# A change to a kernel

A Trainium2 kernel in Tile. Each change is traced through the code before it is run; then its result is given, and at the end why.

## The inputs

From the reference program:

~~~python
D_MODEL = 1024
BATCH = 1
SEQ = 2048
DEPTH = 1
DEC_BATCH = 8
DEC_SEQ = 4
PAST_LEN = 8192
PAGE_SIZE = 128
HEAD_DIM = 64
N_HEADS = 8
N_KV_HEADS = 2
GROUP = N_HEADS // N_KV_HEADS
ATTN_DIM = N_HEADS * HEAD_DIM
KV_DIM = N_KV_HEADS * HEAD_DIM
WINDOW = 128
BLOCK = WINDOW
ROPE_THETA = 500000.0
ROPE_DIM = HEAD_DIM // 4
CONV_DIM = D_MODEL // 2
CONV_WIDTH = 31
FFN_DIM = -(-8 * D_MODEL // (3 * 256)) * 256
RMS_EPS = 1e-6
LN_EPS = 1e-5
NEG_INF = -1e30
IN_SIZES = (ATTN_DIM, KV_DIM, KV_DIM, CONV_DIM, CONV_DIM, D_MODEL, D_MODEL)
IN_COLS = sum(IN_SIZES)
IN_SPLITS = tuple(int(s) for s in np.cumsum(IN_SIZES)[:-1])
kernel_name = "hybrid_conformer_conv_swa_sink_decoder_step"
_first_inputs = setup_inputs
_narrow_inputs = setup_inputs
~~~

The reference program's inputs, by name, type and shape:

~~~text
x_prompt: float32 [1, 2048, 1024]
x_sample: float32 [8, 4, 1024]
state_k_win: float32 [1, 8, 128, 2, 64]
state_v_win: float32 [1, 8, 128, 2, 64]
state_conv: float32 [1, 8, 30, 512]
c_prompt: float32 [1, 1024]
c_sample: float32 [8, 1024]
norm1_g: float32 [1, 1024]
norm2_g: float32 [1, 1024]
w_ada: float32 [1, 1024, 6144]
b_ada: float32 [1, 6144]
w_in: float32 [1, 1024, 3840]
sinks: float32 [1, 8]
w_attn_o: float32 [1, 512, 1024]
conv_w: float32 [1, 31, 512]
conv_b: float32 [1, 512]
conv_ln_g: float32 [1, 512]
conv_ln_b: float32 [1, 512]
w_conv_o: float32 [1, 512, 1024]
w_out: float32 [1, 1024, 1024]
w_ffn_in: float32 [1, 1024, 5632]
w_ffn_out: float32 [1, 2816, 1024]
final_norm_g: float32 [1024]
~~~

## The kernel

This version passes the check below. Parts that the changes do not touch are left out, as marked.

~~~python
from functools import partial
from contextlib import ExitStack
import numpy as np
import concourse.bass as bass
import concourse.tile as tile
from concourse import mybir
from concourse._compat import with_exitstack
F32 = mybir.dt.float32
F32R = mybir.dt.float32r
AF = mybir.ActivationFunctionType
ALU = mybir.AluOpType
AX = mybir.AxisListType
D = 1024
# ... lines 14 to 23 left out
KD = D // 128
# ... lines 25 to 30 left out
GROUPS = [
    dict(t0=0, w=1024, chunks=[(0, 512), (512, 512)], out=[(0, 336), (336, 336), (672, 352)]),
    dict(t0=1024, w=1056, chunks=[(0, 352), (352, 352), (704, 352)], out=[(0, 352), (352, 352), (704, 352)]),
]
PASSES = [
# ... lines 36 to 105 left out
class Builder:
    def __init__(self, ctx, tc, a, o):
# ... lines 108 to 110 left out
        P = bass.MemoryType.PSUM
        self.big = ctx.enter_context(tc.tile_pool(name="big", bufs=30))
        self.tmpp = ctx.enter_context(tc.tile_pool(name="tmpp", bufs=11))
        self.wrp = ctx.enter_context(tc.tile_pool(name="wrp", bufs=2))
# ... lines 115 to 117 left out
        self.pmm = ctx.enter_context(tc.tile_pool(name="pmm", bufs=4, space=P))
        self.pss = ctx.enter_context(tc.tile_pool(name="pss", bufs=2, space=P))
        self.ptt = ctx.enter_context(tc.tile_pool(name="ptt", bufs=2, space=P))
        self.xT_d = [[self.dram(f"xT{g}_{f}", (128, GROUPS[g]["w"])) for f in range(KD)] for g in range(2)]
        self.x2_d = {(g, c): self.dram(f"x2s{g}{c}", (KD, 128, 352)) for g, c in ((0, 2), (1, 1), (1, 2))}
        self.gate_d = [[self.dram(f"gate{g}_{m}", (128, GROUPS[g]["w"])) for m in range(16)] for g in range(2)]
        self.tasks = []
        self.soon = []
        self.task_t = 0.0
        self.task_dt = 4200
# ... lines 128 to 131 left out
        self.room = self.banks = 0
# ... lines 133 to 135 left out
    def slot(self, name, w=SLOT, dt=F32):
        return self.big.tile([128, w], dt, tag="s", name=name)
    def tmp(self, name, w=512, dt=F32):
        return self.tmpp.tile([128, w], dt, tag="tmp", name=name)
    def mm(self):
        return self.pmm.tile([128, 512], F32, tag="mm", name="mm")
    def ps(self):
        return self.pss.tile([128, 512], F32, tag="ps", name="ps")
    def pt(self):
        return self.ptt.tile([128, 512], F32, tag="pt", name="pt")
    def bank(self):
        self.banks += 1
        return self.mm() if self.banks % 3 else self.pt()
    def add_unit(self, key, fill):
        self.plan.append((key, fill, None))
    def add_parts(self, keys, fills):
        st = {}
        for j, key in enumerate(keys):
            self.plan.append((key, fills[j] if j < len(fills) else None, (st, j)))
    def w_dma(self):
# ... lines 156 to 158 left out
        if fill is not None:
            if i < self.n_boot:
                raw = self.slot("wr0", 1024)
            else:
                src = self.raw_from(i)
                raw = self.slot("wr", 1024) if src == "slot" else self.wrp.tile([128, 1024], F32, tag="wr", name="wr")
                self.raw_live[src] += 1
                self.room -= src == "slot"
# ... lines 167 to 174 left out
    def raw_from(self, i):
        key, _, part = self.plan[i]
        if self.raw_live["wr"] < 2:
            return "wr"
        spare = self.raw_extra and self.room > 0 and not self.raw_live["slot"]
        return "slot" if spare and (part is not None or key[0] == "fo") else None
    def raw_free(self, i):
        src = self.raw_src.pop(i)
        self.raw_live[src] -= 1
        self.room += src == "slot"
# ... lines 185 to 201 left out
    def w_conv(self):
        i = len(self.units)
        raw = self.raws[i]
        key, _, part = self.plan[i]
# ... lines 206 to 267 left out
        live = set(self.pair_of[self.done:])
# ... lines 269 to 279 left out
    def w_done(self, n=1):
        self.done += n
        self.w_prefetch()
    def build_plan(self):
# ... lines 284 to 325 left out
        order = self.in_order(0)
        for q, keys in ((2, []), (0, order[:2]), (3, order[2:3]), (1, order[3:4])):
            for u in range(4):
                self.add_unit(("ada", q, u), ada(q, u))
            for key in keys:
                add_in(key)
        self.n_boot = len(self.plan)
        self.boot_ada = {i for i, (key, *_) in enumerate(self.plan) if key[0] == "ada"}
# ... lines 334 to 338 left out
        for g in range(2):
            for n, key in enumerate(self.in_order(g)):
# ... lines 341 to 375 left out
        return out + [("G1", KF - 2), ("G1", KF - 1), ("G2", KF // 2 - 2), ("G2", KF // 2 - 1)]
    def step(self, gens, i=0):
        try:
            return next(gens[i])
        except StopIteration:
            gens.pop(i)
            return 1
    def pump(self, slack=1400, lag=3500):
        if self.tasks and self.T.t >= self.task_t:
            self.task_t = max(self.task_t, self.T.t - 3000) + self.task_dt
            self.step(self.tasks)
        self.V.t = max(self.V.t, self.T.t - lag)
        self.w_prefetch()
        i = 0
        while i < len(self.soon):
            if self.step(self.soon, i) is None:
                i += 1
        i = 0
        while i < len(self.bg) and self.V.t < self.T.t + slack:
            if self.step(self.bg, i) is None:
                i += 1
    def drain(self):
        while self.tasks or self.bg:
            if self.tasks:
                self.step(self.tasks)
            i = 0
            while i < len(self.bg):
                if self.step(self.bg, i) is None:
                    i += 1
        self.V.t = self.T.t
    def run(self, gen):
        for _ in gen:
            pass
    def gemm(self, ps, cw, terms, hi_first=False, mid=False):
        n = len(terms)
        mms = []
        for wh, wl, xh, xl in terms:
            mms += [(0, wh, xh), (1, wh, xl), (0, wl, xh)]
        if hi_first:
            mms.sort(key=lambda t: t[0])
        for i, (_, w, x) in enumerate(mms):
            self.T.matmul(ps[:, :cw], w, x, start=(i == 0), stop=(i == 3 * n - 1))
            if mid and i == 3 * n // 2 - 1:
                self.pump()
    def gemm_tile(self, unit, act, c0, cw, nk=8, mo=0, hi_first=False, mid=False):
        wh = unit[0].rearrange("p (k m) -> p k m", k=nk)
        wl = unit[1].rearrange("p (k m) -> p k m", k=nk)
        ps = self.mm()
        s = slice(mo * 128, mo * 128 + 128)
        self.gemm(ps, cw, [(wh[:, k, s], wl[:, k, s], act[k][0][:, c0:c0 + cw], act[k][1][:, c0:c0 + cw]) for k in range(nk)],
                  hi_first, mid)
        return ps
    def gemm_group(self, keys, act, g, evac, hi_first=False, ready=None, chunks=None):
        units = [self.w_next(k) for k in keys]
        evs = [evac(k) for k in keys]
        chunks = chunks or GROUPS[g]["chunks"]
        for n, (c0, cw) in enumerate(chunks):
            while ready is not None and ready() < c0 + cw:
                self.step(self.bg)
            for u, ev in zip(units, evs):
                ps = self.gemm_tile(u, act, c0, cw, hi_first=hi_first)
                ev(ps, c0, cw)
                self.pump()
                if n == len(chunks) - 1:
                    self.w_done()
    def sample_cols(self, g, c0, cw):
        if g == 1 and c0 + cw == GROUPS[1]["w"]:
            return cw - NS, True
        return cw, False
    def bview(self, ap):
        return ap.rearrange("p (b t) -> p b t", t=S_LEN)
    def bvec(self, m, f):
        return m[:, f, 1:9].unsqueeze(2).to_broadcast([128, NB_S, S_LEN])
    def params_load(self):
        nc, a = self.nc, self.a
        crow = self.crow = self.slot("crow", 1024)
        nc.sync.dma_start(out=crow[0:1], in_=a["c_prompt"])
        nc.sync.dma_start(out=crow[1:9], in_=a["c_sample"])
        self.ident = self.const.tile([128, 128], F32, name="ident")
        nc.sync.dma_start(out=self.ident, in_=a["ident"])
    def params(self):
        nc, c, crow = self.nc, self.const, self.crow
        self.crow = None
        self.ones = c.tile([128, 128], F32, name="ones")
        self.V.memset(self.ones, 1.0)
        self.mean_d = c.tile([128, 1], F32, name="mean_d")
        self.V.memset(self.mean_d, 1.0 / D)
        self.mean_c = c.tile([128, 1], F32, name="mean_c")
        self.V.memset(self.mean_c, 1.0 / CD)
        self.mhalf = c.tile([128, 1], F32, name="mhalf")
        self.V.memset(self.mhalf, -0.5)
        self.rv = c.tile([128, 6, 3], F32, name="rv")
        self.V.memset(self.rv, 1.0)
        self.uh = c.tile([128, KC, CW - 1], F32, name="uh")
        self.V.memset(self.uh, 0.0)
        ps = self.pt()
        for k in range(KD):
            self.T.transpose(ps[:, k * 9:k * 9 + 9], crow[:9, k * 128:k * 128 + 128], self.ident[:9, :9])
        cT = self.cT = c.tile([128, KD, 18], F32, name="cT")
        self.V.memset(cT, 0.0)
        nc.scalar.activation(out=cT[:, :, :9], in_=ps[:, :72].rearrange("p (k b) -> p k b", b=9), func=AF.Silu)
        self.cs2 = c.tile([128, KD, 18], F32R, name="cs2")
        self.V.tensor_copy(self.cs2[:, :, :9], cT[:, :, :9])
        self.V.tensor_tensor(out=self.cs2[:, :, 9:], in0=cT[:, :, :9], in1=self.cs2[:, :, :9].bitcast(F32), op=ALU.subtract)
        self.mods = {n: c.tile([128, KD, 9], F32, name=f"mod_{n}") for n in self.MODN}
    def vec_load(self):
        nc, a, c = self.nc, self.a, self.const
        rows = self.vrows = self.slot("vrows", 128)
        r0 = 0
        self.vec = c.tile([128, 76], F32, name="vec")
        self.voff = {}
        for name, n in VROWS:
            nc.sync.dma_start(out=rows[r0:r0 + n], in_=a[name].rearrange("o (n p) -> (o n) p", p=128))
            self.voff[name] = r0
            r0 += n
    def vec_turn(self):
        r0 = sum(n for _, n in VROWS)
        rows, self.vrows = self.vrows, None
        ps = self.pt()
        self.T.transpose(ps[:, :r0], rows[:r0, :], self.ident[:r0, :r0])
        self.V.tensor_copy(self.vec, ps[:, :r0])
    def params2(self):
        nc, a, c = self.nc, self.a, self.const
        self.cw = c.tile([128, KC, CW], F32, name="cw")
        wr = self.slot("cwr", CD)
        nc.sync.dma_start(out=wr[:CW], in_=a["conv_w"][0])
        ps = self.pt()
# ... lines 503 to 531 left out
    def ada_unit(self, q, u):
# ... lines 533 to 535 left out
        if u == 0:
            self.ada_flush()
            self.ada_ps = self.mm()
        ps = self.ada_ps
# ... lines 540 to 547 left out
        self.w_done()
# ... lines 549 to 553 left out
        def tail():
            pt = ps
            for i in range(4):
                self.T.transpose(pt[:, i * 18:i * 18 + 18], row[:18, i * 128:i * 128 + 128], self.ident[:18, :18])
            n, f0 = self.MODN[q // 2], (q % 2) * 4
            dst = self.mods[n][:, f0:f0 + 4]
            p3 = pt[:, :72].rearrange("p (f b) -> p f b", f=4)
# ... lines 561 to 583 left out
    def x_cols(self, g, c0, w):
        if c0 >= 1024:
            return self.a["x_sample"].rearrange("b t d -> (b t) d")[c0 - 1024:c0 - 1024 + w]
        t0 = GROUPS[g]["t0"] + c0
# ... lines 588 to 595 left out
    def x_block(self, g, c0, cw, tiles, ss, keep, squares=True, act=False):
        nc = self.nc
        nf = min(KD, 512 // cw)
        for n, f0 in enumerate(range(0, KD, nf)):
            ps = self.mm() if squares is None and n % 4 > 1 else self.pt()
# ... lines 601 to 618 left out
    def x_squares(self, tiles, ss, vector=False):
# ... lines 620 to 627 left out
    def x_spill(self, g, c0, cw, keep):
        for f in range(KD):
# ... lines 630 to 635 left out
    def x_second(self):
        ss = self.ss1
        blocks = [(i * 256, 256) for i in range(4)] + [(1024, NS)]
        tiles = self.x_load(1, *blocks[0])
        yield None
        for i, (c0, cw) in enumerate(blocks):
# ... lines 642 to 645 left out
    def diag(self, r, t0, toks):
        dg = self.tmp("dg")
        full = sum(1 for _, w in toks if w == 128)
# ... lines 649 to 658 left out
    def diag_bcast(self, dg, toks):
        ps = self.ps()
        full = sum(1 for _, w in toks if w == 128)
# ... lines 662 to 699 left out
    def h_chunk(self, g, keep, rb, c0, cw, fs=range(KD)):
# ... lines 701 to 715 left out
    def h_second(self):
        rbs = []
        self.x_order = [(f, c0, cw) for c0, cw in GROUPS[1]["chunks"] for f in range(KD)]
        self.xs = []
        self.x_fetch(0)
        for c0, cw in GROUPS[1]["chunks"]:
# ... lines 722 to 728 left out
        for i, (c0, cw) in enumerate(GROUPS[1]["chunks"]):
            for _ in range(2):
# ... lines 731 to 738 left out
        for i, (c0, cw) in enumerate(GROUPS[1]["chunks"]):
            yield from self.h_chunk(1, None, rbs[i], c0, cw)
            rbs[i] = None
            self.h_ready = c0 + cw
    def in_evac(self, key):
        nc = self.nc
        kind, g, i = key
        W = GROUPS[g]["w"]
        if kind == "gb":
            sg = self.sg = self.slot("sg")
            def evac(ps, c0, cw):
                nc.scalar.activation(out=sg[:, c0:c0 + cw], in_=ps[:, :cw], func=AF.Sigmoid)
        elif kind == "ga":
            sg = self.sg
            u = self.u[i] = self.slot(f"u{i}", CW - 1 + 1024)
            self.V.tensor_copy(u[:, :CW - 1], self.uh[:, i])
            def evac(ps, c0, cw):
                pw, smp = self.sample_cols(g, c0, cw)
                self.V.tensor_tensor(out=u[:, CW - 1 + c0:CW - 1 + c0 + pw], in0=ps[:, :pw], in1=sg[:, c0:c0 + pw], op=ALU.mult)
                if smp:
                    self.V.tensor_tensor(out=self.us[:, i], in0=ps[:, pw:cw], in1=sg[:, c0 + pw:c0 + cw], op=ALU.mult)
        elif kind in "kvq":
            if kind == "k":
                self.cs = [self.slot("cosT"), self.slot("sinT")]
                t0 = GROUPS[g]["t0"]
                for s in range(2):
                    nc.sync.dma_start(out=self.cs[s][:, :W], in_=self.a["cs"][s][:, t0:t0 + W])
                self.sw = [self.slot(f"sw{s}") for s in range(2)]
                for s in self.sw:
                    nc.gpsimd.memset(s, 0.0)
                if g == 1:
                    nc.scalar.activation(out=self.kg[:, :128], in_=self.kg[:, 1024:1152], func=AF.Copy)
                dst = self.kg[:, 128:128 + W]
            elif kind == "v":
                dst = self.vT = self.slot("vT")
            else:
                dst = self.slot(f"q{i}")
                self.q.append(dst)
            def evac(ps, c0, cw):
                nc.scalar.activation(out=dst[:, c0:c0 + cw], in_=ps[:, :cw], func=AF.Copy)
        else:
            def evac(ps, c0, cw):
                st = self.tmp("gst")
                nc.scalar.activation(out=st[:, :cw], in_=ps[:, :cw], func=AF.Copy)
                nc.scalar.dma_start(out=self.gate_d[g][i][:, c0:c0 + cw], in_=st[:, :cw])
        return evac
    def in_done(self, key):
        nc = self.nc
        kind, g, i = key
        W = GROUPS[g]["w"]
        if kind == "ga":
            self.u_ready[i] = True
            self.V.tensor_copy(self.uh[:, i], self.u[i][:, 1024:1024 + CW - 1])
            if i == 0:
                self.bg.append(self.conv_gen(g))
        elif kind == "k":
            self.rope(self.kg[:, 128:128 + W], self.sw[0], W)
        elif kind == "q":
            then = (lambda: self.tasks.append(self.attn_gen(g))) if i == 3 else None
            self.rope(self.q[i][:, :W], self.sw[(i + 1) % 2], W, then)
            if i == 3:
                self.cs = self.sw = None
    def mixer_in(self, g, skip=0):
        order = self.in_order(g)[skip:]
        if g == 1:
            self.boot_state()
            self.tasks += self.finals
            self.task_dt = 4000
            self.gemm_group(order[:3], self.h, g, self.in_evac, True, lambda: self.h_ready)
            for key in order[:3]:
                self.in_done(key)
            order = order[3:]
        for key in order:
            if key[0] == "k":
                while self.tasks:
                    self.step(self.tasks)
                self.gf = None
                self.task_dt = 4200
            self.gemm_group([key], self.h, g, self.in_evac)
            self.in_done(key)
            if key == ("gate", g, 14):
                self.gate_start(g)
            self.ada_next()
        self.h = None
    def boot_state(self):
        self.q = []
        self.u = [None] * KC
        self.u_ready = [False] * KC
    def rope(self, x, sw, W, then=None):
        nc = self.nc
        cos, sin = self.cs
        for b in (0, 64):
            nc.scalar.dma_start(out=sw[b:b + 8, :W], in_=x[b + 8:b + 16])
            nc.scalar.dma_start(out=sw[b + 8:b + 16, :W], in_=x[b:b + 8])
        nc.gpsimd.tensor_tensor(out=sw[:80, :W], in0=sw[:80, :W], in1=sin[:80, :W], op=ALU.mult)
        def rest():
            yield None
            self.V.tensor_tensor(out=x[:80], in0=x[:80], in1=cos[:80, :W], op=ALU.mult)
            yield None
            self.V.tensor_tensor(out=x[:80], in0=x[:80], in1=sw[:80, :W], op=ALU.add)
            if then is not None:
                yield None
                then()
        self.soon.append(rest())
    def hist_raws(self):
        raws = [self.tmp("hraw") for _ in range(2)]
        for r in range(2):
            self.nc.sync.dma_start(out=raws[r][:120], in_=self.a["state_conv"][0, r * 4:r * 4 + 4].rearrange("b t c -> (b t) c"))
        return raws
    def hist_load(self, raws):
        hist = [self.slot(f"hist{i}", 2 * NB_S * 34).rearrange("p (i b t) -> p i b t", i=2, b=NB_S) for i in range(2)]
        def fill():
            for r in range(2):
                ps = self.pt()
                for i in range(KC):
                    self.T.transpose(ps[:, i * 120:i * 120 + 120], raws[r][:120, i * 128:i * 128 + 128], self.ident[:120, :120])
                for i in range(KC):
                    self.V.tensor_copy(hist[i // 2][:, i % 2, r * 4:r * 4 + 4, :CW - 1],
                                       ps[:, i * 120:i * 120 + 120].rearrange("p (b t) -> p b t", t=CW - 1))
                raws[r] = None
                yield None
# ... lines 860 to 862 left out
    def conv_state_out(self):
        nc, o = self.nc, self.o
        ps = self.pt()
# ... lines 866 to 870 left out
        ps = self.pt()
# ... lines 872 to 878 left out
    def conv_gen(self, g):
        nc, G = self.nc, GROUPS[g]
        W, chunks = G["w"], G["chunks"]
# ... lines 882 to 894 left out
        waiting = list(range(KC))
# ... lines 896 to 935 left out
        for c0, cw in chunks:
# ... lines 937 to 950 left out
        for c0, cw in chunks:
# ... lines 952 to 965 left out
    def rstd_bcast(self, g, sm, c0, cw, ones, eps):
# ... lines 967 to 969 left out
        ps = self.ps()
# ... lines 971 to 973 left out
        for t, (c, w) in enumerate(toks):
            self.T.matmul(ps[:w, t:t + 1], sm[:, c:c + w], ones, start=True, stop=True)
        full = sum(1 for _, w in toks if w == 128)
# ... lines 977 to 990 left out
    def v_block(self, g, n, i):
        nc = self.nc
        ps = self.pt()
# ... lines 994 to 1002 left out
        src = self.kg[:, (n + 1) * 128:(n + 2) * 128]
        c0 = (bi + 1) % 2 * 128
# ... lines 1005 to 1017 left out
    def attn_scores(self, qs, kv, mask):
# ... lines 1019 to 1022 left out
        P = []
        for j in range(4):
            ps = self.ps() if j < 2 else self.mm()
# ... lines 1026 to 1028 left out
            for n, keys in enumerate((self.kh, self.kl)):
                self.T.matmul(ps[:, :256 + KPAD], qs[:, j], keys[:, kv], start=(n == 0), stop=(n == 1))
# ... lines 1031 to 1047 left out
    def attn_transpose(self, st):
        nc = self.nc
        out = []
        for s in range(2):
            ps = self.pt()
# ... lines 1053 to 1059 left out
    def attn_pv(self, bi, kv, pt, parts):
        nc = self.nc
        o = self.mm()
        for s, (hi, lo) in enumerate(pt):
# ... lines 1064 to 1069 left out
    def attn_gen(self, g):
        nc = self.nc
        if g == 1:
            ps = self.pt()
# ... lines 1074 to 1128 left out
        W = GROUPS[g]["w"]
# ... lines 1130 to 1135 left out
    def sample_attn(self):
# ... lines 1137 to 1144 left out
        for half in range(2):
            ps = self.pt()
# ... lines 1147 to 1154 left out
        for c0, cw in ((0, 512), (512, 512), (1024, NS)):
            masks.append(self.tmp("smask"))
            nc.sync.dma_start(out=masks[-1][:, :cw], in_=a["smask"][:, c0:c0 + cw])
        for name, src in (("k", self.kg[:, 1152:1184]), ("v", self.vT[:, 1024:1056])):
            ps = self.pt()
# ... lines 1160 to 1168 left out
        acc = self.mm()
        for kv in range(2):
# ... lines 1171 to 1173 left out
            for i, (c0, cw) in enumerate(((0, 512), (512, 512), (1024, NS))):
# ... lines 1175 to 1194 left out
            for part in range(3):
# ... lines 1196 to 1206 left out
                ps = self.pt()
# ... lines 1208 to 1225 left out
    def split(self, src, W, name, eng=None):
# ... lines 1227 to 1231 left out
    def gate_start(self, g):
        self.gate_order = [(m, c0, cw) for m in range(16) for c0, cw in GROUPS[g]["out"]]
# ... lines 1234 to 1248 left out
    def mixer_out(self, g):
        nc, G = self.nc, GROUPS[g]
        W, chunks = G["w"], G["out"]
# ... lines 1252 to 1255 left out
        for m in range(8):
# ... lines 1257 to 1260 left out
            for c0, cw in chunks:
                gt = self.gate_next(g)
                ps = self.gemm_tile(wu, av, c0, cw, nk=4, mo=m % 2)
                self.V.tensor_tensor(out=t[:, c0:c0 + cw], in0=ps[:, :cw], in1=gt, op=ALU.mult)
                self.pump()
            if m % 2:
                self.w_done()
                self.ada_next()
        av = self.av = None
        self.drain()
        cv = self.cv
        mv = []
        for m in range(8):
            if m % 2 == 0:
                wu = self.w_next(("co", g, m // 2))
            hi, lo = self.slot("mh", dt=F32R), self.slot("ml", dt=F32R)
            mv.append((hi, lo))
            for c0, cw in chunks:
                t = self.gate_next(g)
                ps = self.gemm_tile(wu, cv, c0, cw, nk=4, mo=m % 2)
                s = slice(c0, c0 + cw)
                self.V.tensor_tensor(out=t, in0=ps[:, :cw], in1=t, op=ALU.mult)
                self.V.tensor_tensor(out=t, in0=t, in1=t2[m][:, s], op=ALU.add)
                nc.scalar.activation(out=hi[:, s], in_=t, func=AF.Copy)
                self.flush_low()
                self.low = partial(self.V.tensor_tensor, out=lo[:, s], in0=t, in1=hi[:, s].bitcast(F32), op=ALU.subtract)
                self.pump()
            t2[m] = None
            if m % 2:
                self.w_done()
                self.ada_next()
        self.flush_low()
        t = cv = self.cv = None
        self.sq = self.slot("sq")
        x2c = [self.pieces(3) for _ in chunks]
        xl = [[t[:, :cw] for t, _ in x2c[ci][:KD]] for ci, (_, cw) in enumerate(chunks)]
        def xload(m, part):
            if m < KD:
                for ci in part:
                    c0, cw = chunks[ci]
                    nc.sync.dma_start(out=xl[ci][m], in_=self.xT_d[g][m][:, c0:c0 + cw])
        def wo_evac(key, part):
            m = key[2]
            xload(m + 2, part)
            def evac(ps, c0, cw):
                s = slice(c0, c0 + cw)
                ci = chunks.index((c0, cw))
                x = xl[ci][m]
                self.residual(ps, x, "G1", m, cw, self.sample_cols(g, c0, cw)[1])
                if m == 0:
                    nc.scalar.activation(out=self.sq[:, s], in_=x, func=AF.Square)
                else:
                    q = self.tmp("sqt")
# ... lines 1314 to 1320 stand in the diff
            self.rl += [t[:, c0:c0 + cw] for hl in mv for t in hl]
            if (g, ci) in ((0, 2), (1, 1)):
                self.fl += x2c[ci]
            else:
                if (g, ci) == (1, 2):
                    self.x2_load((0, 2), x2c[ci])
                else:
                    self.x2_of[g, ci] = xl[ci]
                self.fl.append((x2c[ci][8][0], None))
            if not self.f_open:
                self.f_drop(self.fl)
            x2c[ci] = xl[ci] = None
            self.bg.insert(0, self.rv_gen(g, ci))
        xload(0, (0, 1))
        xload(1, (0, 1))
        for m in range(5):
            self.gemm_group([("wo", g, m)], mv, g, partial(wo_evac, part=(0, 1)), hi_first=(m == 0), chunks=chunks[:2])
            self.ada_next()
        self.ada_flush()
        keys = [("wo", g, m) for m in (5, 6, 7)]
        units = [self.w_next(k) for k in keys]
        evs = [wo_evac(k, (0, 1)) for k in keys]
        self.room, self.fl, self.rl, self.al = 4, [], [], []
        self.build_next(g)
        for ci in (0, 1):
            for u, ev in zip(units, evs):
                ps = self.gemm_tile(u, mv, *chunks[ci])
                if ci == 1:
                    self.w_done()
                ev(ps, *chunks[ci])
                self.pump()
            chunk_done(ci)
            if ci == 0:
                xload(0, (2,))
                xload(1, (2,))
        units = u = evs = ev = None
# ... lines 1357 to 1364 stand in the diff
        mv = xl = x2c = None
    def residual(self, ps, xs, Gn, m, cw, smp):
        pw = cw - NS if smp else cw
        self.V.scalar_tensor_tensor(out=xs[:, :pw], in0=ps[:, :pw], scalar=self.mods[Gn][:, m, 0:1], in1=xs[:, :pw], op0=ALU.mult, op1=ALU.add)
        if smp:
            t = self.small.tile([128, NS], F32, tag="rs", name="rs")
            self.V.tensor_tensor(out=self.bview(t), in0=self.bview(ps[:, pw:cw]), in1=self.bvec(self.mods[Gn], m), op=ALU.mult)
            self.V.tensor_tensor(out=xs[:, pw:cw], in0=xs[:, pw:cw], in1=t, op=ALU.add)
    def pieces(self, n, dt=F32):
        out = []
        for _ in range(n):
            t, used = self.slot("third", dt=dt), [3]
            out += [(t[:, i * 352:i * 352 + 352], used) for i in range(3)]
        return out
    def f_take(self):
        if not self.fl and self.room > 0:
            self.room -= 1
            self.fl = self.pieces(1)
        return self.fl.pop(0) if self.fl else None
    def f_drop(self, vals):
        for _, used in vals:
            if used is not None:
                used[0] -= 1
                self.room += used[0] == 0
        vals.clear()
    def r_take(self, cw):
        if len(self.rl) < 2 and self.room > 0:
            self.room -= 1
            self.r_new += 1
            self.rl += [t for t, _ in self.pieces(1, F32R)]
        return [self.rl.pop(0)[:, :cw] for _ in range(2)] if len(self.rl) > 1 else None
    def act_piece(self, cw):
        if not self.al and self.room + self.raw_live["slot"] > self.reserve:
            self.room -= 1
            self.a_new += 1
            self.al = [t for t, _ in self.pieces(1, F32R)]
        if self.al:
            return self.al.pop(0)[:, :cw], True
        return self.tmp("act", dt=F32R)[:, :cw], False
    def rv_gen(self, g, ci):
        c0, cw = GROUPS[g]["out"][ci]
        toks = self.tok_tiles(g, 0, cw)
# ... lines 1407 to 1413 stand in the diff
        w = toks[-1][1]
        self.V.tensor_scalar(out=vs[:, :n - 1], in0=ps[:, :n - 1], scalar1=RMS_EPS, scalar2=None, op0=ALU.add)
        self.V.tensor_scalar(out=vs[:w, n - 1:n], in0=ps[:w, n - 1:n], scalar1=RMS_EPS, scalar2=None, op0=ALU.add)
        ps = None
        self.nc.gpsimd.tensor_tensor(out=vs[:, :n], in0=vs[:, :n], in1=self.mhalf.to_broadcast([128, n]), op=ALU.pow)
        for _ in range(2):
            yield None
        self.rv_done.add((g, ci))
        if c0 + cw == GROUPS[g]["w"]:
            self.sq = None
            self.room += 1
        yield 0
    def f_rows(self, src):
        cw = GROUPS[src[0]]["out"][src[1]][1]
        while src not in self.rv_done:
# ... lines 1429 to 1435 stand in the diff
        cw = t.shape[1]
        smp = src == (1, 2)
        pw = cw - NS if smp else cw
        A, B = self.mods["A2"], self.mods["B2"]
        self.V.scalar_tensor_tensor(out=t[:, :pw], in0=x[:, :pw], scalar=A[:, f, 0:1], in1=rb[:, :pw], op0=ALU.mult, op1=ALU.mult)
        if smp:
            ts = self.bview(t[:, pw:])
            self.V.tensor_tensor(out=t[:, pw:], in0=x[:, pw:], in1=rb[:, pw:cw], op=ALU.mult)
            self.V.tensor_tensor(out=ts, in0=ts, in1=self.bvec(A, f), op=ALU.mult)
            self.V.tensor_tensor(out=ts, in0=ts, in1=self.bvec(B, f), op=ALU.add)
        self.nc.scalar.activation(out=t[:, :pw], in_=t[:, :pw], func=AF.Identity, bias=B[:, f, 0:1])
    def f_ahead(self):
        nc, V = self.nc, self.V
        sa, sb = PASSES[2]["src"]
        yield from self.f_rows(sa)
        ra = self.f_rb
        yield 0
        yield from self.f_rows(sb)
        rb = self.f_rb
        self.f_rb = None
        s0, s1, s2 = (self.kg[:, i * 352:i * 352 + 352] for i in range(3))
        s3 = self.mask[:, :352]
        hi, lo = (t.rearrange("p a b -> p (a b)")[:, :352] for t in (self.kh, self.kl))
        def load(t, src, f):
            nc.sync.dma_start(out=t, in_=self.x2_d[src][f])
        def out(name, k, v):
            nc.scalar.activation(out=hi, in_=v, func=AF.Copy)
            nc.gpsimd.tensor_tensor(out=lo, in0=v, in1=hi.bitcast(F32), op=ALU.subtract)
            yield 0
            for t, d in zip((hi, lo), self.op_d[name][k]):
                nc.sync.dma_start(out=d, in_=t.bitcast(F32))
            yield 0
        def minus(o, x, y):
            V.tensor_tensor(out=o, in0=x, in1=y, op=ALU.subtract)
        for k in range(4):
            load(s0, sa, k)
            load(s1, sb, k)
            load(s2, sb, k + 4)
            load(s3, sa, k + 4)
            yield 0
            self.f_value(s0, s0, sa, k, ra)
            yield from out("p1", k, s0)
            self.f_value(s1, s1, sb, k, rb)
            minus(s0, s1, s0)
            yield from out("p5", k, s0)
            self.f_value(s2, s2, sb, k + 4, rb)
            minus(s1, s2, s1)
            yield from out("p7", k, s1)
            yield from out("p3", k, s2)
            minus(s0, s2, s0)
            yield from out("p6", k, s0)
            self.f_value(s3, s3, sa, k + 4, ra)
            yield from out("p2", k, s3)
            minus(s3, s3, s0)
            yield from out("p4", k, s3)
    def f_reload(self):
        for name in PRODUCTS:
            self.h2[name] = []
            for k in range(4):
                while True:
                    hl = self.r_take(352)
                    if hl:
                        break
                    yield None
                for t, d in zip(hl, self.op_d[name][k]):
                    self.nc.sync.dma_start(out=t.bitcast(F32), in_=d)
                self.h2[name].append(tuple(hl))
                hl = t = None
                if k % 2:
                    yield 0
            self.h2_n += 1
        self.raw_extra = True
        self.rl = []
    def x2_fetch(self, n=1):
        while self.x2_order and len(self.xs) < 3 + n:
            src, f = self.x2_order.pop(0)
            t = self.tmp("xx")
            self.nc.scalar.dma_start(out=t[:, :352], in_=self.x2_d[src][f])
            self.xs.append(t[:, :352])
        return self.xs.pop(0) if n else None
    def f_split(self, name, vals, eng):
        for v, _ in vals:
            yield from self.f_half(name, v, eng)
        self.h2_n += 1
    def f_half(self, name, v, eng):
        while True:
            hl = self.r_take(v.shape[1])
            if hl:
                break
            yield None
        hi, lo = hl
        self.nc.scalar.activation(out=hi, in_=v, func=AF.Copy)
        eng.tensor_tensor(out=lo, in0=v, in1=hi.bitcast(F32), op=ALU.subtract)
        self.h2.setdefault(name, []).append((hi, lo))
        hl = hi = lo = None
        yield 0
    def build_next(self, p):
        self.h2, self.h2_n, self.r_new, self.a_new, self.f_open = {}, 0, 0, 0, True
        self.reserve = 7 if p == 2 else 1
        self.raw_extra = False
        self.x2_order = [((0, 2), f) for f in range(KD)] if p == 1 else []
        self.xs = []
        self.x2_fetch(0)
        self.bg.append(self.f_reload() if p == 2 else self.f_build(p))
    def f_build(self, p):
        V, Q = self.V, self.nc.gpsimd
        cw = PASSES[p]["cw"]
        def piece():
            while True:
                t = self.f_take()
                if t:
                    return t[0][:, :cw], t[1]
                yield None
        def minus(out, x, y):
            V.tensor_tensor(out=out, in0=x, in1=y, op=ALU.subtract)
        sa, sb = PASSES[p]["src"]
        yield from self.f_rows(sa)
        rb = self.f_rb
        a, b2 = [], []
        for f in range(KD):
            a.append((yield from piece()))
            self.f_value(a[f][0], self.x2_fetch() if p == 1 else self.x2_of[sa][f], sa, f, rb)
            yield 0
        self.f_rb = rb = None
        yield from self.f_split("p1", a[:4], V)
        yield from self.f_split("p2", a[4:], Q)
        yield from self.f_rows(sb)
        rb = self.f_rb
        for k in range(4):
            b1, t2 = self.tmp("b1")[:, :cw], self.tmp("t2")[:, :cw]
            b2.append((yield from piece()))
            self.f_value(b1, self.x2_of[sb][k], sb, k, rb)
            self.f_value(b2[k][0], self.x2_of[sb][k + 4], sb, k + 4, rb)
            yield 0
            minus(a[k][0], b1, a[k][0])
            minus(b1, b2[k][0], b1)
            minus(t2, b2[k][0], a[k][0])
            minus(a[k + 4][0], a[k + 4][0], t2)
            yield 0
            yield from self.f_half("p6", t2, V)
            yield from self.f_half("p7", b1, Q)
            b1 = t2 = None
        self.f_rb = rb = None
        self.h2_n += 2
        self.f_drop(self.fl)
        self.f_open = False
        t1, a = a[:4], a[4:]
        yield from self.f_split("p5", t1, V)
        self.f_drop(t1)
        yield from self.f_split("p3", b2, Q)
        self.f_drop(b2)
        yield from self.f_split("p4", a, V)
# ... lines 1588 to 1590 left out
    def f_product(self, ps, name, p, f):
# ... lines 1592 to 1601 left out
        cw = PASSES[p]["cw"]
# ... lines 1603 to 1609 left out
        self.w_done()
        if f == KF - 1:
            ops = self.h2.pop(name)
            if name == PRODUCTS[-1]:
                ops = xh = xl = None
                self.room += 16 * (p < 2) + self.r_new
    def f_gate(self, p, f):
        nc, V, cw = self.nc, self.V, PASSES[p]["cw"]
# ... lines 1618 to 1623 left out
        tmp = lambda name: self.tmp(name)[:, :cw]
# ... lines 1625 to 1637 left out
        ps = product("p5")
        add(ub, ps, u3)
        add(u2, ps, u2)
        ps = None
# ... lines 1642 to 1648 left out
            V.tensor_tensor(out=u, in0=u, in1=g, op=ALU.mult)
            hi, lo = self.act_piece(cw), self.act_piece(cw)
            nc.scalar.activation(out=hi[0], in_=u, func=AF.Copy)
            nc.gpsimd.tensor_tensor(out=lo[0], in0=u, in1=hi[0].bitcast(F32), op=ALU.subtract)
            out.append((hi, lo))
        self.act[f] = out
        self.pump()
    def f_down(self, p, pair, last):
        P = PASSES[p]
        cw = P["cw"]
        fs = (2 * pair, 2 * pair + 1)
        def part(w, e, j):
            g, ci = P["src"][e]
            for i in range(4):
                m = j * 4 + i
                ps = self.bank()
                s = [slice(c + i * 128, c + i * 128 + 128) for c in (0, 512)]
                self.gemm(ps, cw, [(w[0][:, c], w[1][:, c], *(t for t, _ in self.act[f][e])) for f, c in zip(fs, s)])
                self.residual(ps, self.x2_of[g, ci][m], "G2", m, cw, (g, ci) == (1, 2))
                self.pump(*((500, 1500) if last and p == 2 else ()))
        if last and p == 2:
            w = [self.w_next(("fo", p, pair, j)) for j in range(2)]
            for e in (1, 0):
                for j in range(2):
                    part(w[j], e, j)
                self.tasks.append(self.final(p, e, self.x2_of.pop(P["src"][e])))
            self.w_done(2)
        else:
            for j in range(2):
                w = self.w_next(("fo", p, pair, j))
                for e in range(2):
                    part(w, e, j)
                self.w_done()
            if last:
                for e in range(2):
                    (self.finals if p == 0 else self.tasks).append(self.final(p, e, self.x2_of.pop(P["src"][e])))
        for f in fs:
            for hl in self.act.pop(f):
                self.al += [t for t, kept in hl if kept]
    def ffn(self, p):
        nc = self.nc
        self.act = {}
        order = self.ffn_order()
        for step, key in enumerate(order):
            last = step == len(order) - 1
            if key[0] == "G1":
                if p == 1 and key[1] == 1:
                    self.task_dt = 5500
                    self.tasks.append(self.f_ahead())
# ... lines 1698 to 1707 stand in the diff
                if p == 0:
                    self.h, self.h_ready, self.h2_free = [None] * KD, 0, True
                    self.bg.append(self.h_second())
                elif p == 1:
                    while self.tasks:
                        self.step(self.tasks)
                    self.room -= 1
# ... lines 1715 to 1721 stand in the diff
            self.f_down(p, key[1], last)
        self.al = []
        if p == 0:
# ... lines 1725 to 1730 stand in the diff
        for m, t in enumerate(self.x2_of[src]):
            self.nc.sync.dma_start(out=t, in_=self.x2_d[src][m])
    def final(self, p, e, x2):
        nc = self.nc
# ... lines 1735 to 1759 stand in the diff
            self.fin = None
    def final_out(self, p, t, w, ps, ss, ys, last):
        nc = self.nc
        ysam = self.o["y_sample"].rearrange("b t d -> (b t) d")
        for i in range(2):
            y, s = ys[i], slice(i * 512, i * 512 + 512)
            if p < 2 or i == 0 and not last:
                nc.scalar.activation(out=y[:w], in_=ps[i][:w], func=AF.Copy, scale=ss[:w, 0:1])
                nc.gpsimd.tensor_tensor(out=y[:w], in0=y[:w], in1=self.gf[:w, s], op=ALU.mult)
            else:
                self.V.scalar_tensor_tensor(out=y[:w], in0=ps[i][:w], scalar=ss[:w, 0:1], in1=self.gf[:w, s], op0=ALU.mult, op1=ALU.mult)
            k = min(w, T - t)
            if k > 0:
                nc.sync.dma_start(out=self.o["y_prompt"][0, t:t + k, s], in_=y[:k])
            if k < w:
                k = max(k, 0)
                nc.sync.dma_start(out=ysam[t + k - T:t + w - T, s], in_=y[k:w])
    def boot(self):
        nc = self.nc
        (c0, cw), (c1, _) = GROUPS[0]["chunks"]
        order = self.in_order(0)[:4]
        self.booting = True
        self.params_load()
        self.raw_to(4)
        x0 = self.x_load(0, c0, cw)
        self.vec_load()
        self.raw_to(11)
        self.params()
        self.conv_to(4)
        for u in range(4):
            self.ada_unit(2, u)
        def halves():
            pair = [self.slot(f"xT{f}", 1024) for f in range(KD // 2)]
            return [p[:, e:e + 512] for p in pair for e in (0, 512)]
        keep = halves()
        ss0 = self.const.tile([128, 2, 9], F32, name="ss0")
        self.ss1 = self.const.tile([128, 2, 9], F32, name="ss1")
        self.V.memset(self.ss1, 1.0)
        self.x_squares(x0, ss0, True)
        self.run(self.x_block(0, c0, cw, x0, ss0, keep, None))
        x0 = None
        self.vec_turn()
        self.ada_flush()
        self.x_rstd(ss0, 0, 4)
        toks = self.tok_tiles(0, c0, cw)
        dg = self.diag(ss0[:, 0], 0, toks)
        self.conv_to(8)
        self.ada_unit(0, 0)
        self.ada_unit(0, 1)
# ... lines 1809 to 1814 left out
        self.h = [None] * KD
        self.boot_state()
        wu = [self.w_next(order[i]) for i in range(2)]
        pss = [self.mm() for _ in range(2)]
# ... lines 1819 to 1833 left out
        wu.append(self.w_next(order[2]))
# ... lines 1835 to 1837 left out
        pss.append(self.mm())
# ... lines 1839 to 1842 left out
        wu.append(self.w_next(order[3]))
# ... lines 1844 to 1856 left out
        evs = [self.in_evac(k) for k in order]
# ... lines 1858 to 1867 left out
        pss.append(self.mm())
# ... lines 1869 to 1882 left out
        pss = [self.mm() for _ in range(2)]
        for k in range(8):
            part(k, c1, (0, 1))
        for i, key in enumerate(order):
            ps = pss[i] if i < 2 else self.gemm_tile(wu[i], self.h, c1, cw)
            evs[i](ps, c1, cw)
            self.w_done()
# ... lines 1890 to 1892 left out
    def program(self):
# ... lines 1894 to 1897 left out
        self.x2_of, self.rv_done = {}, set()
        self.boot()
        for g in range(2):
# ... lines 1901 to 1904 left out
            if g == 0:
                while self.h_ready == 0:
# ... lines 1907 to 1923 left out
def kernel(**inputs):
# ... lines 1925 to 1942 left out
    return tuple(r.results[0][f"out_{name}"] for name, _ in _OUTS)
~~~

## The check

Each version is built for the chip and then run in the instruction-level simulator with its race detector on. The run must end, and the outputs must be finite and agree with the reference within bounds. A version can fail by a data race, a semaphore race, a deadlock, NaN or inf, wrong values, a read of memory that it has not written, or a refusal by the build. The simulator fills memory that was never written with NaN and refuses most reads of bytes that still belong to an earlier tile. Tile gives a tile its slot at its first write; tiles of one tag take their slots in the order in which the code first writes them, while other ready work may be reordered; a deadlock over slots is found when the kernel is built.

## Change 1, to the kernel above

~~~diff
--- before.py
+++ after.py
@@ -1314,7 +1314,7 @@
                     nc.scalar.activation(out=q[:, :cw], in_=x, func=AF.Square)
                     self.V.tensor_tensor(out=self.sq[:, s], in0=self.sq[:, s], in1=q[:, :cw], op=ALU.add)
                 if (g, ci) in self.x2_d:
-                    nc.sync.dma_start(out=self.x2_d[g, ci][m][:, :cw], in_=x)
+                    nc.scalar.dma_start(out=self.x2_d[g, ci][m][:, :cw], in_=x)
             return evac
         def chunk_done(ci):
             c0, cw = chunks[ci]
@@ -1357,8 +1357,8 @@
         for m in range(8):
             u, ev = self.w_next(("wo", g, m)), wo_evac(("wo", g, m), (2,))
             ps = self.gemm_tile(u, mv, *chunks[2], mid=True)
+            self.w_done()
             ev(ps, *chunks[2])
-            self.w_done()
             self.pump()
         u = ev = ps = None
         chunk_done(2)
@@ -1407,7 +1407,7 @@
         n = len(toks)
         ps = self.ps()
         vs = self.rv[:, g * 3 + ci]
-        for _ in range(6 if ci == 2 else 2):
+        for _ in range(6 if ci == 2 else 4):
             yield None
         for t, (c, w) in enumerate(toks):
             self.T.matmul(ps[:w, t:t + 1], self.sq[:, c0 + c:c0 + c + w], self.mean_d, start=True, stop=True)
@@ -1429,7 +1429,7 @@
             yield None
         toks = self.tok_tiles(0, 0, cw)
         dg = self.diag(self.rv[:, src[0] * 3 + src[1]], 0, toks)
-        for _ in range(2):
+        for _ in range(3):
             yield None
         self.f_rb = self.diag_bcast(dg, toks)
     def f_value(self, t, x, src, f, rb):
@@ -1698,10 +1698,7 @@
                 if p == 2 and key[1] == 2:
                     while self.tasks:
                         self.step(self.tasks)
-                    self.room -= 6
                     self.reserve = 1
-                    for src in PASSES[2]["src"]:
-                        self.x2_load(src, self.pieces(3))
                 self.f_gate(p, key[1])
                 continue
             if key[1] == KF // 2 - 2:
@@ -1715,7 +1712,7 @@
                     a_new = self.a_new
                     self.build_next(2)
             if last:
-                self.task_dt = 3200
+                self.task_dt = 2200
                 if p < 2:
                     self.gf = self.slot("gf", 1024)
                     nc.sync.dma_start(out=self.gf, in_=self.a["final_norm_g"].partition_broadcast(128))
@@ -1725,6 +1722,13 @@
             self.raw_extra = False
         elif p == 1:
             self.room += a_new
+    def x2_again(self, src):
+        pieces = self.pieces(3)
+        cw = GROUPS[src[0]]["out"][src[1]][1]
+        self.x2_of[src] = [t[:, :cw] for t, _ in pieces[:KD]]
+        for m, t in enumerate(self.x2_of[src]):
+            self.nc.sync.dma_start(out=t, in_=self.x2_d[src][m])
+            yield None
     def x2_load(self, src, pieces):
         cw = GROUPS[src[0]]["out"][src[1]][1]
         self.x2_of[src] = [t[:, :cw] for t, _ in pieces[:KD]]
@@ -1735,25 +1739,28 @@
         cw = PASSES[p]["cw"]
         for c, w in self.tok_tiles(0, 0, cw):
             end = p == 2 and e == 0 and c + w == cw
-            ps = (self.mm(), self.mm()) if end else (self.ps(), self.pt())
+            ps = (self.mm(), self.mm()) if end else (self.ps(), self.pt() if p == 2 else self.ps())
             ss = self.small.tile([128, 2], F32, tag="fs", name="fs")
             ys = [self.tmp("y"), self.tmp("y")]
             for i in range(2):
                 for f in range(4):
                     self.T.transpose(ps[i][:w, f * 128:f * 128 + 128], x2[i * 4 + f][:, c:c + w], self.ident)
                 nc.scalar.activation(out=ys[i][:w], in_=ps[i][:w], func=AF.Square, accum_out=ss[:w, i:i + 1])
+            if p < 2:
+                yield 0
             self.V.tensor_tensor(out=ss[:w, 0:1], in0=ss[:w, 0:1], in1=ss[:w, 1:2], op=ALU.add)
             self.V.tensor_scalar(out=ss[:w, 0:1], in0=ss[:w, 0:1], scalar1=1.0 / D, scalar2=RMS_EPS, op0=ALU.mult, op1=ALU.add)
             nc.gpsimd.tensor_tensor(out=ss[:w, 0:1], in0=ss[:w, 0:1], in1=self.mhalf[:w], op=ALU.pow)
             self.flush_final()
             self.fin = partial(self.final_out, p, PASSES[p]["t0"] + e * cw + c, w, ps, ss, ys, end)
             ps = ss = ys = None
+            yield 0
             if p < 2:
                 self.flush_final()
-            yield 0
+                yield 0
         if p == 1:
             x2 = None
-            self.room += 3
+            self.soon.append(self.x2_again(PASSES[2]["src"][e]))
     def flush_final(self):
         if self.fin is not None:
             self.fin()
~~~

### Trace

1. The hunks, in order.
   - `wo_evac`: the store of `x` to `x2_d[g, ci][m]` moves from the SP queue to the ACT queue.
   - `mixer_out`, third chunk: `self.w_done()` moves ahead of `ev(ps, *chunks[2])`. This touches weight slots and one `mm` bank.
   - `rv_gen`: 4 idle yields instead of 2 when ci is 0 or 1. This touches `sq`, `rv` and one `ps` bank.
   - `f_rows`: 3 idle yields instead of 2 between `diag` (tag `tmp`) and `diag_bcast` (tag `ps`).
   - `ffn`, p == 2, key G1 2: `self.room -= 6` and the two `x2_load` calls go.
   - `ffn`, last step: `task_dt` 3200 becomes 2200.
   - New `x2_again(src)`: a generator taking three `s` slots, with eight loads, one per step.
   - `final`: for p < 2 the bank pair becomes `ps`, `ps` instead of `ps`, `pt`, with three yields per token tile. For p == 1, `room += 3` is replaced by `self.soon.append(self.x2_again(...))`.

2. Store on the ACT queue. Operands are an fp32 SBUF piece and a DRAM slice `[:, :cw]`; the shape and dtype are unchanged, with no cast, transpose or accumulate. The Trainium skill's page on DMA allows a plain copy from SP or ACT, and warns that two DMAs are not ordered by sharing a queue. Readers of `x2_d` are `x2_load`, `x2_again`, `x2_fetch` and `f_ahead`, from either queue. Tile records the write and later read of the DRAM tile and places the waits, so no order depends on the queue. Closed.

3. `w_done` before `ev`. Could the prefetch reuse the weight before the matmuls have read it? `ps = self.gemm_tile(u, mv, *chunks[2], mid=True)` has already traced every read of `u`, so any rewrite is tracked after them. Could prefetch work wait on `ps`? `w_conv` fills weight tiles; `ev` reads `ps` and writes `x`. Neither feeds the other. The ci == 1 loop already uses `self.w_done()` ahead of `ev(ps, *chunks[ci])` with the same data. Closed as to operands.

4. `rv_gen` delay. Could `self.sq = None` from ci 2 come before ci 1 reads `self.sq`? `bg.insert(0, ...)` puts ci 2 in front. Generator ci 1 needs 4 idle steps before its matmuls. Between `chunk_done(1)` and `chunk_done(2)` there are 8 tiles, each with a mid pump and an end pump, so 16 pumps. Generator ci 2 then takes 6 + 2 further idle steps. A None step advances the index, so ci 1 is stepped in the same loops. For ci 0 the margin is larger. Consumers wait at `while src not in self.rv_done`. Closed, with the margin resting on pumps that are not starved by V time.

5. `f_rows`. `dg` is held one more step. Its writes are traced before the wait and the read is in `diag_bcast`. The delay alters no operand; the pressure is one `tmp` buffer for one more step. Closed.

6. `final` with two `ps` banks. `pss` has bufs=2, so a tile takes both. For p < 2, per token tile: transposes write ps[0], then ps[1]; ACT squares both; yield; V and GpSimd make `ss`; `self.fin` is set; yield; `flush_final` reads both; yield. The next tile's pair is requested only after that flush has been traced. Tile 1 therefore waits for tile 0's reads, which depend only on tile 0's `ss` and `ys`. No cycle within `final`.

7. Can another generator take a `ps` between those yields and lock? Such a tile, Z, waits for slot 0, released by `final_out`. `final_out` reads ps, ss, gf and ys, none made from Z. One dangerous shape is X held, F0, F1, then Y where X's release needs Y. For p == 0 the finals run in `mixer_in(1)`, beside `h_second` and perhaps `conv_gen(1)`. `h_second` keeps `rbs` for three chunks, more than two banks, which points to copies; `diag_bcast` and `conv_gen` bodies are left out. For p == 1 the finals run in `ffn(2)`, where the background is `f_reload`, which takes no `ps`; `f_ahead` was drained by `while self.tasks` in pass 1. No cycle is shown. PSUM total is unchanged at 4 + 2 + 2 = 8 banks.

8. `self.fin` across yields. Could two finals interleave and overwrite it? `self.step(self.tasks)` always steps index 0, so finals run one after another, and each p < 2 tile flushes before its last yield. For p == 2 there is still one yield per tile. Closed.

9. Slot count of `x2_again`. Formerly each p == 1 final returned 3 to `room`, 6 in all, and key G1 2 took 6. Now neither happens, and the three slots that the final's x2 held go straight to `pieces(3)`. The net is 0 in both. `f_reload` needs 7 × 4 × 2 = 56 pieces, 19 slots, which come from `16 * (p < 2) + self.r_new` of pass 1, not from these 6. First writes of the three slots come at m = 0, 3 and 6; the old x2 reads are already traced by then. Closed as to slots.

10. `reserve` stays 7 until key G1 2 while `room` lacks the 6. Does `act_piece` fall back to `tmp` more often? With 19 + 6 + 1 (`gf`) of 30 slots taken, about 4 remain, below 7, so gates 0 and 1 take 8 `tmp` buffers of 11. Before, after the first final, 4 + 3 = 7 was also not above 7; only after the second did it pass. Eight steps at 3200 are about 25.6 us, roughly the length of two gates (14 products of about 12 matmuls of 352 columns), so the passing code sat near the same state. Gates 2 and 3 then draw slots with `reserve = 1`. The remaining 3 buffers must serve the `f_gate` temporaries, whose lines are partly left out. A shortage here would be a deadlock, and the printed lines do not show one; it stays open.

11. Are the x2 loads traced before `residual` reads them? At key G1 2 `while self.tasks` finishes both finals, so both `x2_again` are at least in `soon`. Each pump steps every `soon` entry once; the first step sets `x2_of[src]` and loads m = 0, so 8 pumps give m = 0..7. The reader is `self.x2_of[g, ci][m]` in `f_down`. `ffn_order` ends G1 20, G1 21, G2 9, G2 10, and G2 0 comes after G1 2, before G1 3. Gate 2 contains 7 products and an end pump. It pumps 7 times before the read, the end pump included. The pumps between products are in `f_gate`, partly in left-out lines; `f_down` also pumps between reads. A lack of loads would raise a KeyError or an unwritten read, but nothing printed shows it.

12. Load contents. `x2_again` makes the same `[:, :cw]` views and reads `x2_d[src][m]` like `x2_load`, with src from `PASSES[2]["src"][e]`, the same pair as the old loop. Both keys are set, and `f_down` later pops both. Matches.

13. `task_dt` 2200. A final now takes about 9 steps plus its end, so two take 20 steps, 44 us. Those not finished by key G1 2 are drained there; pass 0's are drained at key k. Only pacing changes.

14. Weighing. No certain fault was found. The riskiest access is the p = 2 `residual` read of x2 pieces, covered by the `soon` loop in `pump` after the drain at key G1 2; next are the `tmp` pressure in step 10 and the doubly held `ps` banks, closed by `self.flush_final()` before the next pair. The forecast is a pass, with deadlock the main alternative.

Verdict before the run: it passes the check (chance of passing: 70 in 100).

### Result

The version deadlocked.

~~~text
DeadlockException: Deadlock detected!
Tile ub_23644 (needed by I-23658, InstTensorTensor from kernel.py::82) is waiting for a slot of tag 'tmp' of pool 'tmpp' (bufs=11); all of that tag's slots are held by act_23299, act_23300, act_23304, act_23305, act_23502, act_23503, act_23507, act_23508, ga_23580, u2_23560, u3_23620.
Tile wr_23687 (needed by I-23688, InstDMACopy from kernel.py::287) is waiting for a slot of tag 'wr' (without tag= or offset=, a tile's tag is its name) of pool 'wrp' (bufs=2); all of that tag's slots are held by wr_23498, wr_23598.
Tile mm_23740 (needed by I-23741, InstMatmult from kernel.py::82) is waiting for a slot of tag 'mm' (without tag= or offset=, a tile's tag is its name) of pool 'pmm' (bufs=4); all of that tag's slots are held by mm_23645, mm_23661, mm_23715, mm_23724.
If the tiles on a line above must be live at the same time, raise bufs= for their tag or give some of them another tag.
  line 1947, in kernel: with tile.TileContext(nc) as tc:
~~~

## Trying a fix

Step 10 found it: `ub_23644` needs the twelfth `tmp` buffer, beside eight `act` tiles, `ga_23580`, `u2_23560` and `u3_23620`. The old 7 kept 6 for reloads that `x2_again` now serves outside `room`; a repair must lower `reserve` to 1 before gate 0.

~~~diff
--- before.py
+++ after.py
@@ -1532,5 +1532,5 @@
     def build_next(self, p):
         self.h2, self.h2_n, self.r_new, self.a_new, self.f_open = {}, 0, 0, 0, True
-        self.reserve = 7 if p == 2 else 1
+        self.reserve = 1
         self.raw_extra = False
         self.x2_order = [((0, 2), f) for f in range(KD)] if p == 1 else []
~~~

With about 4 in `room`, three slots give nine pieces. Gates 0 and 1 take eight, so gate 2 starts without `act` tiles in `tmp`. `f_reload` should not starve, since a gate's first `act_piece` follows all seven products. The x2 slots stay outside `room`. Later pressure should match the passing kernel's three activation slots. The risk is a slot miscount in left-out lines, or a fault in the new finals or `x2_again` that this deadlock hid. Chance of passing: 80 in 100.

The patched version passed the check.

The run confirms that the lower reserve ends the deadlock and that no further fault shows in the check; it was not run on a chip. The patch cures the fault for the check and keeps all of change 1. "a repair must lower `reserve` to 1 before gate 0" is too strong: a larger `bufs` for `tmpp` could also supply buffers, if another pool gave up the SBUF for it. The `self.reserve = 1` left at key G1 2 is now redundant. That seven products precede `act_piece` rests on left-out lines, as do the gate order and the figure of about 4 in `room`.

## Why change 1 failed

By the check's text, first writes of one tag keep code order, so a later tile cannot pass one that waits for a slot. Two gates' `act` tiles stay held until `f_down`, which is traced behind the third gate. Before the change, each pass-1 `final` credited 3 to `room`, so the test against 7 could succeed before key G1 2 took the 6 back.

On a chip. The build stops while the instructions are being ordered, so no program exists and nothing reaches a chip.

The trace in hindsight. Step 10 reached the place and left it: it computed "8 `tmp` buffers of 11" and then wrote "the printed lines do not show one; it stays open". It took comfort in "the passing code sat near the same state". That comparison needed finishing: once both finals have ended, 4 + 6 = 10, and 10, 9 and 8 all exceed 7, so from then on three slots can give up to nine pieces. After the change no drain of the finals can raise `room`. With 3 buffers left, `add(ub, ps, u3)`, `add(u2, ps, u2)` and the later `in1=g` name four candidates in `f_gate`, enough to rank deadlock first. Step 14 instead ranked the `residual` read above the `tmp` pressure and forecast a pass.

Step 9 closed on "The net is 0 in both". The net holds only from key G1 2 on; before it, once both finals have ended, the changed code has 6 less room against an unchanged reserve.

Step 7's doubt about the `ps` pair did not come true: the patched version keeps that pair and passed.

To carry over. When a change removes a matched credit and debit from a slot budget such as `room`, recompute every threshold that was sized for the credited amount, such as `reserve`, over the interval between them. Then count the tiles that fall back to the other pool against its `bufs`.
